# A change to a kernel

A Trainium2 kernel in raw Bass. Each change is traced through the code before it is run; then its result is given, and at the end why.

## The inputs

From the reference program:

~~~python
D_MODEL = 1024
BATCH = 1
SEQ = 1024
DEPTH = 1
DEC_BATCH = 8
DEC_SEQ = 16
PAST_LEN = 512
CHUNK = 64
Q_BLOCK = 128
EPS = 1e-6
M_HEAD_DIM = 64
M_INNER = D_MODEL
M_HEADS = M_INNER // M_HEAD_DIM
M_GROUPS = 4
M_HPG = M_HEADS // M_GROUPS
M_STATE = 128
CONV_W = 4
CONV_DIM = M_INNER + 2 * M_GROUPS * M_STATE
SB_HEAD_DIM = 64
SB_HEADS = D_MODEL // SB_HEAD_DIM
SB_WIDTH = SB_HEADS * SB_HEAD_DIM
SB_SCALE = SB_HEAD_DIM ** -0.5
D_FF = -(-8 * D_MODEL // (3 * 256)) * 256
PLE_DIM = 256
OFF_Z = 0
OFF_XBC = OFF_Z + M_INNER
OFF_DT = OFF_XBC + CONV_DIM
OFF_Q = OFF_DT + M_HEADS
OFF_K = OFF_Q + SB_WIDTH
OFF_V = OFF_K + SB_WIDTH
OFF_GA = OFF_V + SB_WIDTH
OFF_GB = OFF_GA + D_MODEL
IN_COLS = OFF_GB + D_MODEL
kernel_name = "ssd_stickbreaking_gated_hybrid_step"
~~~

The reference program's inputs, by name, type and shape:

~~~text
x_prompt: float32 [1, 1024, 1024]
x_sample: float32 [8, 16, 1024]
cache_k: float32 [1, 8, 16, 512, 64]
cache_v: float32 [1, 8, 16, 512, 64]
state_conv: float32 [1, 8, 3, 2048]
state_ssm: float32 [1, 8, 16, 64, 128]
p_prompt: float32 [1, 1, 1024, 256]
p_sample: float32 [1, 8, 16, 256]
norm_mix_g: float32 [1, 1024]
w_in: float32 [1, 1024, 8208]
conv_w: float32 [1, 4, 2048]
conv_b: float32 [1, 2048]
dt_bias: float32 [1, 16]
a_log: float32 [1, 16]
d_skip: float32 [1, 16]
mnorm_g: float32 [1, 1024]
w_a: float32 [1, 1024, 1024]
w_b: float32 [1, 1024, 1024]
w_out: float32 [1, 1024, 1024]
norm_ffn_g: float32 [1, 1024]
w_gate: float32 [1, 1024, 2816]
w_up: float32 [1, 1024, 2816]
w_down: float32 [1, 2816, 1024]
norm_ple_g: float32 [1, 1024]
w_ple_gate: float32 [1, 1024, 1024]
w_ple: float32 [1, 256, 1024]
final_norm_g: float32 [1024]
~~~

## The kernel

This version passes the check below. Parts that the changes do not touch are left out, as marked.

~~~python
import numpy as np
from contextlib import ExitStack
import concourse.bass as bass
from concourse import mybir
from concourse.alu_op_type import AluOpType as ALU
F32 = mybir.dt.float32
F32R = mybir.dt.float32r
BF16 = mybir.dt.bfloat16
ACT = mybir.ActivationFunctionType
ds = bass.ds
D, SEQ, NB, TD, PAST = 1024, 1024, 8, 16, 512
EPS = 1e-6
NEG = -1e30
P = 128
KT = D // P
# ... lines 16 to 19 left out
PT = SEQ // P
# ... lines 21 to 23 left out
FT = DFF // P
# ... lines 25 to 35 left out
HEAD = 4
# ... lines 37 to 40 left out
class Steps:
# ... lines 42 to 51 left out
    def end(self, passes):
        assert self.pos == self.per, (self.pos, self.per)
# ... lines 54 to 66 left out
        self.S = S
    def load(self, sp, u0, per, i, src):
        S = self.S
# ... lines 70 to 73 left out
        S = self.S
# ... lines 75 to 78 left out
        S = self.S
# ... lines 80 to 83 left out
def product_block(S, pe, slot, acc, rhs, rb, ready, free, kts=KT, more=None):
    if ready is not None:
# ... lines 86 to 92 left out
    for k in range(kts):
        for w, a in ((hi, a_hi), (hi, a_lo), (lo, a_hi)):
            last = pe.matmul(acc[:, 0:RBN], w[:, k, :], a[:, k, rows],
                             start=(n == 0), stop=(n == 3 * kts - 1 and more is None))
            n += 1
    if more is not None:
        last = more()
# ... lines 100 to 111 left out
def stage_prologue(nc, S, A, first_tiles):
    with ExitStack() as ctx:
        def sb(name, shape, dt=F32):
            return ctx.enter_context(nc.sbuf_tensor(name, shape, dt))
# ... lines 116 to 132 left out
        with nc.Block() as block:
            @block.sync
            def _(sp):
                def rows_in(r):
                    src = A.x_prompt[0, r * P:(r + 1) * P, :] if r < PT else A.x_sample.rearrange("b t d -> (b t) d")
# ... lines 138 to 157 left out
            def _(pool):
# ... lines 159 to 163 left out
                def fill(t, v):
                    link(pool.memset(t, v))
                def sel(out, in_, op, fill_, base, pattern, cm):
                    link(pool.affine_select(out=out, in_=in_, compare_op=op, fill=fill_, base=base,
                                            pattern=pattern, channel_multiplier=cm))
                fill(S.ident[:, :], 0.0)
                sel(S.ident[:, :], S.ident[:, :], ALU.not_equal, 1.0, 0, [[-1, P]], 1)
                fill(S.ones[:, :], 1.0)
# ... lines 172 to 177 left out
                fill(S.tmp[:, :], 0.0)
# ... lines 179 to 181 left out
                for h, m in ((0, mask_f), (1, mask_g)):
                    v = m[:, :].rearrange("p (b s) -> p b s", s=TD)
                    fill(m[:, :], 1.0)
# ... lines 185 to 188 left out
                for j in range(2):
                    fill(S.mask_s[j][:, :], NEG)
# ... lines 191 to 193 left out
            def _(act):
# ... lines 195 to 198 left out
                act.nop().then_inc(S.o_read, HEAD)
# ... lines 200 to 218 left out
                for r, later in enumerate(((5,), (6, 7), (8,))):
# ... lines 220 to 228 left out
            def _(dve):
                for s in (S.lo_done, S.acc_read_v, S.tp_drained, S.p_done, S.dve_steps.sem):
# ... lines 231 to 245 left out
                for g, (r0, r1) in enumerate(groups):
# ... lines 247 to 271 left out
                    for k in range(KT):
                        last = pe.transpose(pt[r % 3][:, k, :], x_rows[r][:, k * P:(k + 1) * P], S.ident[:, :])
                    last.then_inc(x_t, 1)
                pe.wait_ge(vec_in, 6 * 16)
                pe.transpose(pv[:, :], vec_rows[:, :], S.ident[0:V_ALL, 0:V_ALL]).then_inc(vec_t, 1)
def double_units():
    out = []
    for t in range(PT):
        n = (t + 1) * P
        top = max(0, n - n % 512 if n % 512 else n - 512)
# ... lines 282 to 290 stand in the diff
    if DU[d][0] == "s":
        j = DU[d][1]
        return [("new", j, 0, 0, P, True, False), ("old", j, 0, 0, PAST, False, True)]
    _, t, s0, n, first, final = DU[d]
# ... lines 295 to 307 stand in the diff
def left_of(u):
    return UNITS[u][2]
def before_on_left(u):
    return max((m for m in range(u) if left_of(m) == left_of(u)), default=None)
def fill_slots(blocks):
    out = [[] for _ in range(SLOTS)]
    n = blocks * KT
    for q in range(n):
        at = out[q * SLOTS // n]
        m, k = q // KT, q % KT
        if at and at[-1][0] == m:
            at[-1] = (m, at[-1][1], k + 1)
        else:
            at.append((m, k, k + 1))
    return out
FILL = {False: fill_slots(12), True: fill_slots(6)}
def block_slot(last, m):
    return next(n for n, at in enumerate(FILL[last]) if any(x[0] == m and x[2] == KT for x in at))
def block_steps(last):
    out = [[] for _ in range(STEPS)]
    for m in range(6 if last else 12):
        out[block_slot(last, m) // 2].append(m)
    return out
BLOCKS_AT = {last: block_steps(last) for last in (False, True)}
def rows_slots(last):
    out = [[] for _ in range(SLOTS)]
    if not last:
        for m in range(6):
            out[block_slot(False, m) + 1].append(("kv"[m // 3], m % 3))
    return out
ROWS_AT = {last: rows_slots(last) for last in (False, True)}
# ... lines 339 to 352 stand in the diff
NTP = len(TP[False])
TP_PAIRS = len(KV) + NTP * (NH // 2 - 1) + len(TP[True])
STAGE_OF = (1, 0, 1, 0, 1, 0, None, None, None, 0, 1, 0)
class Turn:
    def __init__(self, i, par, last=False):
# ... lines 358 to 368 stand in the diff
        sem = S.sem
        q_hi, q_lo = sb("q_hi", [P, ROWS], F32R), sb("q_lo", [P, ROWS], F32R)
        k_hi = [sb(f"k_hi{n}", [P, ROWS], F32R) for n in range(2)]
        k_lo = [sb(f"k_lo{n}", [P, ROWS], F32R) for n in range(2)]
        k_new = [sb(f"k_new{n}", [P, P]) for n in range(2)]
        q_diag = sb("q_diag", [P, NB, 2, TD])
        stage = [sb(f"qkv_stage{n}", [P, RBN]) for n in range(2)]
        kv_out = [sb(f"kv_out{n}", [P, 3, P]) for n in range(2)]
        v_rows = S.v_rows
        keep = [sb(f"keep{n}", [P, 512]) for n in range(2)]
        wgt = [sb(f"wgt{n}", [P, 512]) for n in range(4)]
        left = [sb(f"left{n}", [P, SEQ + 1]) for n in range(2)]
        w_t = [sb(f"w_t{n}", [P, 4, P]) for n in range(4)]
        kc = sb("k_cache", [P, 4, 4, 2, HD])
        vc = sb("v_cache", [P, 4, 2, 4, HD])
        kc_t = sb("k_cache_t", [P, 4, PAST])
        o_t = sb("o_t", [P, ROWS])
        o_s = sb("o_sample", [P, P])
        gate = [sb(f"gate{n}", [P, RBN]) for n in range(2)]
        def bank(name):
# ... lines 389 to 396 stand in the diff
        new_done, packed, zeroed, v_turned = sem("new_done"), sem("packed"), sem("zeroed"), sem("v_turned")
        k_out = A.new_k_prompt[0, 0], A.new_k_sample[0]
        v_out = A.new_v_prompt[0, 0], A.new_v_sample[0]
        PRE_BLOCKS, PRE_TILES = 9, 3
        def b_end(i, m):
            return HEAD + b0 + PRE_BLOCKS + 12 * i + m + 1
        def pre_end(m):
            return HEAD + b0 + m + 1
        def pre_tp(ev):
            return HEAD + KV.index(ev) + 1
        def turns(fori):
            with fori(0, N // 2 - 1) as q:
                for par in range(2):
                    yield Turn(2 * q + par, par)
            yield Turn(N - 2, 0)
            yield Turn(N - 1, 1, True)
# ... lines 413 to 417 left out
        with nc.Block() as block:
            @block.sync
            def _(sp):
                for s in (o_stored, *kv_stored, *gate_stored):
                    sp.nop().then_inc(s, DMA_HEAD)
                def cache_k(i, j, free):
                    if free is not None:
# ... lines 425 to 429 left out
                def cache_v(t, j):
                    sp.wait_ge(S.av_done, t.unit(U_OLD[0]) if j else HEAD + NU * t.i)
# ... lines 432 to 435 left out
                def store_rows(p, m, drained):
                    sp.wait_ge(S.tp_drained, drained)
# ... lines 438 to 449 left out
                def store_gate(t, rb):
                    sp.wait_ge(S.acc_read_a, b_end(t.i, (0 if t.last else 6) + rb))
# ... lines 452 to 462 left out
                for j, (p, n) in enumerate(((1, 1), (0, 2), (1, 3))):
                    for m in range(3):
                        if j < 2:
                            store_rows(0, 3 * j + m, pre_tp(KV[3 * j + m]))
                    S.W.load(sp, u0 + 4 + j, 4, 0, tiles(p, n))
                for t in turns(sp.Fori):
                    for s in range(STEPS):
                        if s == 0:
                            cache_v(t, 0)
                        for ev in ROWS_AT[t.last][2 * s] + ROWS_AT[t.last][2 * s + 1]:
                            store_rows(t.i + 1, KV.index(ev), t.tp(ev))
                        for m in BLOCKS_AT[t.last][s]:
                            if m // 3 == (0 if t.last else 2):
# ... lines 476 to 488 stand in the diff
            @block.tensor
            def _(pe):
                def product(block, tile, m, k0, k1):
                    a, slot, rb = acc[block % 2], (u0 + tile) % 2, m % 3
                    hi, lo = [w[slot][:, :].rearrange("p (k c) -> p k c", k=KT) for w in (S.w_hi, S.w_lo)]
                    rows = slice(rb * RBN, (rb + 1) * RBN)
                    for k in range(k0, k1):
                        for n, (w, x) in enumerate(((hi, S.R0_hi), (hi, S.R0_lo), (lo, S.R0_hi))):
                            last = pe.matmul(a[:, 0:RBN], w[:, k, :], x[:, k, rows],
                                             start=(k == 0 and n == 0), stop=(k == KT - 1 and n == 2))
                    if k1 == KT:
                        last.then_inc(S.acc_done, 1)
                def fill(t, slot):
                    for m, k0, k1 in FILL[t.last][slot]:
                        if k0 == 0:
                            pe.wait_ge(S.lo_done, HEAD + u0 + PRE_TILES + 4 * t.i + m // 3 + 1)
                            pe.wait_ge(S.acc_read_a, b_end(t.i, m) - 2)
                        product(b0 + PRE_BLOCKS + m, PRE_TILES + m // 3, m, k0, k1)
                def turn_rows(ev, n, staged, free):
                    pe.wait_ge(S.acc_read_a, staged)
# ... lines 509 to 524 stand in the diff
                    for s in range(4):
                        last = pe.transpose(out[:, s * P:(s + 1) * P], kc[:, b % 4, s, :, :].rearrange("p h d -> p (h d)"), S.ident[:, :])
                    last.then_inc(S.tp_done, 1)
                def scores(t, d):
                    pe.wait_ge(S.gg_done, HEAD + NU * t.i + 2 * d)
                    if DU[d][0] == "p":
                        _, r, s0, n, first, final = DU[d]
                        if first and r % 3 == 0:
                            pe.wait_ge(packed, 6 * t.i + 3 + r // 3 + 1)
                        cut = s0 + n > r * P
                        for m, (q, k) in enumerate(((q_hi, k_hi), (q_lo, k_hi), (q_hi, k_lo))):
# ... lines 536 to 546 left out
                    j = DU[d][1]
# ... lines 548 to 552 left out
                    pe.wait_ge(S.tp_drained, t.tp(("cache", 4 * j + 3)))
# ... lines 554 to 558 left out
                def transposes(t, d):
                    for u in (2 * d, 2 * d + 1):
                        kind, n = UNITS[u][0], UNITS[u][4]
                        pe.wait_ge(S.pw_done, t.unit(u))
                        out = open_tp(t, ("w", u))
                        w = wgt[u % 4]
                        for c in range(n // P):
                            src = w[:, c:PAST:4] if kind == "old" else w[:, c * P:(c + 1) * P]
                            last = pe.transpose(out[:, c * P:(c + 1) * P], src, S.ident[:, :])
                        last.then_inc(S.tp_done, 1)
                def values(t, d):
                    u = 2 * d
                    pe.wait_ge(S.tp_drained, t.tp(("w", u + 1)))
                    o = ob[o_bank(d) % 2]
                    w0, w1 = w_t[u % 4], w_t[u % 4 + 1]
                    if DU[d][0] == "p":
                        _, r, s0, n, first, final = DU[d]
                        if first:
                            pe.wait_ge(S.o_read, HEAD + NO * t.i + o_bank(d) - 1)
                        for c in range(n // P):
                            for h, w in enumerate((w0, w1)):
                                last = pe.matmul(o[64 * h:64 * h + 64, 0:P],
                                                 v_rows[t.par][:, s0 // P + c, 64 * h:64 * h + 64], w[:, c, :],
                                                 start=(first and c == 0), stop=(final and c == n // P - 1))
                                if c == n // P - 1:
                                    last.then_inc(S.av_done, 1)
                        return
                    pe.wait_ge(S.o_read, HEAD + NO * t.i + o_bank(d) - 1)
                    pe.matmul(o[:, 0:P], w0[:, 0, :], v_rows[t.par][:, PT, :], start=True, stop=False).then_inc(S.av_done, 1)
                    pe.wait_ge(vc_in, 128 * t.i + 64 * (DU[d][1] + 1))
                    for c in range(4):
                        for b in range(4):
                            last = pe.matmul(o[32 * b:32 * b + 32, 0:P], w1[:, c, 32 * b:32 * b + 32],
                                             vc[:, b, :, c, :], start=False, stop=(c == 3))
                    last.then_inc(S.av_done, 1)
                def turn_o(t, j):
                    pe.wait_ge(S.o_read, HEAD + NO * t.i + O_BANKS.index(("s", j)) + 1)
                    out = open_tp(t, ("o", j))
                    pe.transpose(out[:, 0:P], o_s[:, :], S.ident[:, :]).then_inc(S.tp_done, 1)
                def pre_rows(m):
                    ev = KV[m]
                    turn_rows(ev, None, pre_end(m), HEAD + m - 1)
                for m in range(PRE_BLOCKS):
                    pe.wait_ge(S.lo_done, HEAD + u0 + m // 3 + 1)
                    pe.wait_ge(S.acc_read_a, HEAD + b0 + m - 1)
                    product(b0 + m, m // 3, m, 0, KT)
                    if 1 <= m <= 6:
                        pre_rows(m - 1)
                for t in turns(pe.Fori):
# ... lines 608 to 625 stand in the diff
                    cols = slice(rb * RBN, (rb + 1) * RBN)
                    act.activation((q_hi if kind == "q" else k_hi[par])[:, cols], src, ACT.Copy)
                    if rb == 2 and kind == "k":
                        act.activation(k_new[par][:, :], src[:, 2 * P:3 * P], ACT.Copy).then_inc(new_done, 1)
                    if rb == 2 and kind == "q":
                        act.wait_ge(zeroed, 1)
                        for h in range(2):
                            half = slice(64 * h, 64 * h + 64)
                            act.activation(q_diag[half, :, h, :], src[half, 2 * P:3 * P].rearrange("p (b t) -> p b t", t=TD),
                                           ACT.Copy).then_inc(new_done, 1)
                    act.activation(buf[:, :], src, ACT.Copy).then_inc(S.acc_read_a, 1)
                def pre_block(m):
                    act.wait_ge(S.acc_done, pre_end(m))
                    src, buf = acc[(b0 + m) % 2][:, 0:RBN], stage[m % 2]
                    if 2 <= m < 8:
                        act.wait_ge(S.tp_done, pre_tp(KV[m - 2]))
# ... lines 642 to 648 left out
                def copy_block(t, m):
                    act.wait_ge(S.acc_done, b_end(t.i, m))
# ... lines 651 to 664 left out
                    elif m < 6:
                        act.wait_ge(packed, n + min(m - 1, 3))
                        act.wait_ge(S.tp_done, t.tp(KV[m - 2]))
                    elif m < 11:
                        act.wait_ge(S.tp_done, t.tp(("v", 2)))
# ... lines 670 to 675 left out
                def last_block(t, m):
# ... lines 677 to 679 left out
                    act.wait_ge(S.acc_done, b_end(t.i, m))
# ... lines 681 to 683 left out
                def copy_block_gate(t, rb):
                    act.wait_ge(S.acc_done, b_end(t.i, rb))
# ... lines 686 to 693 left out
                def sigmoids(t, u):
                    n = UNITS[u][4]
                    act.wait_ge(S.z_done, t.unit(u))
                    act.wait_ge(S.p_done, t.unit(u) - 2)
                    act.activation(keep[u % 2][:, 0:n], zb[u % 2][:, 0:n], ACT.Sigmoid, scale=-SB_SCALE)\
                       .then_inc(S.kk_done, 1)
                    if u >= 4:
                        act.wait_ge(S.tp_done, t.tp(("w", u - 4)))
                    act.activation(wgt[u % 4][:, 0:n], zb[u % 2][:, 0:n], ACT.Sigmoid, scale=SB_SCALE)\
                       .then_inc(S.gg_done, 1)
                def read_o(t, d):
                    act.wait_ge(S.av_done, t.unit(2 * d + 1))
                    if o_bank(d) == 0:
                        act.wait_ge(o_stored, DMA_HEAD + 16 * t.i)
                    kind, r = DU[d][:2]
                    src = ob[o_bank(d) % 2]
                    if kind == "p":
                        act.activation(o_t[:, r * P:(r + 1) * P], src[:, 0:P], ACT.Copy).then_inc(S.o_read, 1)
                    else:
                        if r == 1:
                            act.wait_ge(S.tp_done, t.tp(("o", 0)))
                        act.activation(o_s[:, :], src[:, 0:P], ACT.Copy).then_inc(S.o_read, 1)
                for m in range(PRE_BLOCKS):
                    pre_block(m)
                    if m % 3 == 2:
                        S.W.split_hi(act, u0 + 2 + m // 3, 4, 0, pre_end(m))
                for t in turns(act.Fori):
                    for s in range(STEPS):
# ... lines 722 to 729 stand in the diff
                            else:
                                copy_block(t, m)
                            if m % 3 == 2:
                                S.W.split_hi(act, u0 + PRE_TILES + 2 + m // 3, 4, t.i, b_end(t.i, m))
            @block.vector
            def _(dve):
                def low(buf, kind, rb, par, staged):
                    cols = slice(rb * RBN, (rb + 1) * RBN)
                    dve.wait_ge(S.acc_read_a, staged)
                    hi, lo = (q_hi, q_lo) if kind == "q" else (k_hi[par], k_lo[par])
                    dve.tensor_tensor(lo[:, cols], buf[:, :], hi[:, cols].bitcast(F32), ALU.subtract).then_inc(packed, 1)
                def drain_rows(p, par, ev, src, done):
                    kind, x = ev
                    m = KV.index(ev)
                    dve.wait_ge(S.tp_done, done)
                    dve.wait_ge(kv_stored[m % 2], DMA_HEAD + kv_before(p, m))
                    rows = src[:, 0:RBN].rearrange("p (r c) -> p r c", c=P)
                    if kind == "v":
                        dve.tensor_copy(v_rows[par][:, 3 * x:3 * x + 3, :], rows).then_inc(v_turned, 1)
                        dve.wait_ge(v_turned, 3 * p + x + 1)
                        dve.tensor_copy(kv_out[m % 2][:, :, :], v_rows[par][:, 3 * x:3 * x + 3, :])\
                           .then_inc(S.tp_drained, 1)
# ... lines 752 to 758 stand in the diff
                        return
                    dve.wait_ge(S.tp_done, t.tp(ev))
                    if kind == "cache":
                        dve.wait_ge(S.z_done, t.unit(U_OLD[0]) if x >= 4 else HEAD + NU * t.i)
                        dve.tensor_copy(kc_t[:, x % 4, :], src[:, :]).then_inc(S.tp_drained, 1)
                    elif kind == "w":
                        dve.wait_ge(S.av_done, t.unit(x) - 4)
                        c = UNITS[x][4] // P
                        dve.tensor_copy(w_t[x % 4][:, 0:c, :], src[:, 0:c * P].rearrange("p (c m) -> p c m", c=c))\
                           .then_inc(S.tp_drained, 1)
                    else:
                        if x == 0:
                            dve.wait_ge(o_stored, DMA_HEAD + 16 * t.i)
                        for h in range(2):
                            cols = slice(SEQ + 64 * x, SEQ + 64 * x + 64)
                            ins = dve.tensor_copy(
                                o_t[64 * h:64 * h + 64, cols].rearrange("p (b t) -> p b t", t=TD),
                                src[64 * h:64 * h + 64, 0:P].rearrange("p (b h t) -> p b h t", h=2, t=TD)[:, :, h, :])
                            if h == 1:
                                ins.then_inc(S.tp_drained, 1)
                def scan(t, u):
                    n, first = UNITS[u][4:6]
                    c0, c1 = turn_columns(u)
                    dve.wait_ge(S.kk_done, t.unit(u))
                    prev = before_on_left(u)
                    if first:
                        dve.wait_ge(S.pw_done, HEAD + NU * t.i if prev is None else t.unit(prev))
                    else:
                        dve.wait_ge(S.p_done, t.unit(prev))
                    lf = left[left_of(u)]
                    k = keep[u % 2]
                    dve.tensor_tensor_scan(rev(lf, c0, c1), rev(k, 0, n), rev(k, 0, n),
                                           lf[:, c1:c1 + 1], ALU.mult, ALU.bypass).then_inc(S.p_done, 1)
                dve.memset(q_diag[:, :, :, :], 0.0).then_inc(zeroed, 1)
                for n in range(2):
                    dve.memset(left[n][:, SEQ:SEQ + 1], 1.0)
                for m in range(PRE_BLOCKS):
                    if m // 3 != 1:
                        low(stage[m % 2], "q" if m >= 6 else "k", m % 3, 0, pre_end(m))
                    if 1 <= m <= 6:
                        drain_rows(0, 0, KV[m - 1], tp[(m - 1) % 2], pre_tp(KV[m - 1]))
                    if m % 3 == 2:
                        S.W.split_lo(dve, u0 + 2 + m // 3, 4, 0, pre_end(m))
                for t in turns(dve.Fori):
# ... lines 803 to 821 stand in the diff
                            if m % 3 == 2:
                                S.W.split_lo(dve, u0 + PRE_TILES + 2 + m // 3, 4, t.i, b_end(t.i, m))
            @block.gpsimd
            def _(pool):
                for t in turns(pool.Fori):
                    for u in range(NU):
                        n = UNITS[u][4]
                        c0, c1 = turn_columns(u)
                        pool.wait_ge(S.gg_done, t.unit(u))
                        pool.wait_ge(S.p_done, t.unit(u))
# ... lines 832 to 834 left out
def stage_steps(nc, S, A):
    with ExitStack() as ctx:
        def sb(name, shape, dt=F32):
            return ctx.enter_context(nc.sbuf_tensor(name, shape, dt))
        def bank(name):
            return ctx.enter_context(nc.psum_tensor(name, [P, 512], F32))
# ... lines 841 to 845 left out
        tb, sums, ends, batch = bank("dt_rows"), bank("sums"), bank("ends"), bank("batch_ends")
# ... lines 847 to 849 left out
        with nc.Block() as block:
            @block.tensor
            def _(pe):
# ... lines 853 to 856 left out
                n = PT * NH
# ... lines 858 to 881 left out
            def _(dve):
# ... lines 883 to 895 left out
                dve.tensor_copy(dt_t[:, 0:D].rearrange("p (h d) -> p h d", h=NH),
                                S.dta[:, PT, :].unsqueeze(2).to_broadcast([P, NH, HD])).then_inc(dve_s, 1)
# ... lines 898 to 906 left out
for _c in range(PT):
    SSD_TP += [("rows", _c + 1), ("h0", _c)]
SSD_TP.append("state")
# ... lines 910 to 915 left out
def stage_ssd(nc, S, A, b0, ba0, u0, t0, tiles, next_tiles):
    BPI, PER = 24, 8
    HC = HPG * HD
    with ExitStack() as ctx:
        def sb(name, shape, dt=F32):
            return ctx.enter_context(nc.sbuf_tensor(name, shape, dt))
        def bank(name):
            return ctx.enter_context(nc.psum_tensor(name, [P, 512], F32))
# ... lines 924 to 950 left out
        acc = [bank("sacc0"), bank("sacc1")]
        tp = [bank("stp0"), bank("stp1")]
        al, cbb, stb, yy = bank("decay_rows"), bank("cb"), bank("states"), bank("ys")
# ... lines 954 to 963 left out
        S.y_stored = y_st
        def b_end(i, n):
            return HEAD + b0 + BPI * i + n + 1
        def a_end(i, n):
            return HEAD + ba0 + BPI * i + n + 1
        def tpv(i, ev):
            return HEAD + t0 + NTP2 * i + SSD_TP.index(ev) + 1
        def channels(i):
            return ((0, 2, i * HC), (2, 1, D + i * NS), (3, 1, D + NG * NS + i * NS))
        with nc.Block() as block:
            @block.sync
            def _(sp):
# ... lines 976 to 989 left out
                def body(i, first, last):
# ... lines 991 to 1005 left out
                    sp.wait_ge(S.tp_drained, tpv(i, "tail"))
# ... lines 1007 to 1013 left out
                    sp.wait_ge(S.tp_drained, tpv(i, "state"))
# ... lines 1015 to 1032 left out
                sp.wait_ge(S.tp_drained, tpv(NG - 1, "tail"))
# ... lines 1034 to 1039 left out
            def _(pe):
# ... lines 1041 to 1047 left out
                def open_tp(i, ev):
                    n = SSD_TP.index(ev)
                    pe.wait_ge(S.tp_drained, HEAD + t0 + NTP2 * i + n - 1)
                    return tp[n % 2]
# ... lines 1052 to 1067 left out
                def back(i, c):
# ... lines 1069 to 1075 left out
                    if c < PT:
                        pe.wait_ge(h_done, PT * i + i + c + 1)
# ... lines 1078 to 1086 left out
                    pe.wait_ge(S.tp_drained, tpv(i, ("h0", NB - 1)))
# ... lines 1088 to 1093 left out
                    pe.wait_ge(h_done, PT * i + i + PT + 1)
# ... lines 1095 to 1141 left out
                def rest(i):
# ... lines 1143 to 1150 left out
                    for c in range(RT):
                        product(i, 15 + c)
                        if c < PT:
# ... lines 1154 to 1164 left out
            def _(act):
                act.nop().then_inc(e_done, START)
                def split(i, j):
                    S.W.split_hi(act, u0 + j + 2, PER, i, b_end(i, 3 * j + 2))
                def copy_block(i, n):
                    act.wait_ge(S.acc_done, b_end(i, n))
# ... lines 1171 to 1223 left out
                def body(i, first):
                    for n in range(15):
# ... lines 1226 to 1230 left out
                        if n in SILU_AT:
                            silu_sig(i, SILU_AT.index(n))
# ... lines 1233 to 1248 left out
            def _(dve):
# ... lines 1250 to 1255 left out
                def drain(i, ev):
                    dve.wait_ge(S.tp_done, tpv(i, ev))
                    return tp[SSD_TP.index(ev) % 2]
                def split(i, j):
                    S.W.split_lo(dve, u0 + j + 2, PER, i, b_end(i, 3 * j + 2))
# ... lines 1261 to 1270 left out
                def conv(i, m):
# ... lines 1272 to 1279 left out
                    for t in range(4):
                        for out, src in ((p_out, p_in[:, t:t + SEQ]), (s_out, s_in[:, :, t:t + TD])):
# ... lines 1282 to 1287 left out
                            if t == 3 and out is s_out:
# ... lines 1289 to 1291 left out
                def tails(i):
# ... lines 1293 to 1296 left out
                    src = drain(i, "tail")
                    dve.wait_ge(tail_st, DMA_HEAD + 96 * i)
                    dve.tensor_copy(tail_t[:, :, :].rearrange("r q c -> r (q c)"), src[0:n, :]).then_inc(S.tp_drained, 1)
                def rows(i, c):
                    src = drain(i, ("rows", c))
# ... lines 1302 to 1306 left out
                    dve.tensor_copy(b_rows[c % 2][:, :], src[:, HC:HC + NS]).then_inc(S.tp_drained, 1)
                def decays(i, c):
# ... lines 1309 to 1313 left out
                    dve.tensor_tensor(cbm[:, :], cbb[:, 0:P], (S.tri if c < PT else S.tri_s)[:, :], ALU.mult)
# ... lines 1315 to 1339 left out
                def keep_h0(i, b):
                    src = drain(i, ("h0", b))
                    if b == 0:
                        dve.wait_ge(y_read, START + RT * i)
                    dve.tensor_copy(h0_t[b][:, :], src[:, 0:2 * P]).then_inc(S.tp_drained, 1)
# ... lines 1345 to 1357 left out
                def sample_states(i):
                    outputs(i, PT)
# ... lines 1360 to 1362 left out
                    src = drain(i, "state")
                    dve.wait_ge(state_st, DMA_HEAD + 32 * i)
                    dve.tensor_copy(state_out[:, :, :].rearrange("p q n -> p (q n)"), src[:, 0:2 * P])\
                       .then_inc(S.tp_drained, 1)
                    for r in range(4):
                        dve.wait_ge(st_done, START + 12 * i + PT + r + 1)
# ... lines 1369 to 1381 left out
                def body(i, first):
                    steps.body(i, SSD_STEPS)
                    src = drain(i, "hist")
                    dve.wait_ge(xl_done, START + i)
                    dve.tensor_copy(xp[:, :, XW:].rearrange("p q (b s) -> p q b s", b=NB)[:, :, :, 0:PAD],
                                    src[:, :].rearrange("p (q n) -> p q n", q=4)[:, :, 0:NB * PAD]
                                    .rearrange("p q (b s) -> p q b s", s=PAD))\
                       .then_inc(S.tp_drained, 1)
# ... lines 1390 to 1396 left out
                    dve.wait_ge(S.tp_drained, tpv(i, "hist"))
# ... lines 1398 to 1406 left out
                    for c in range(RT):
                        mix(i, c)
                        if c < PT:
# ... lines 1410 to 1414 left out
                        if c < PT:
                            outputs(i, c)
                            advance(i, c)
                        if c == PT - 1:
                            dve.tensor_tensor(b_blk[:, :, :], b_rows[PT % 2][:, :].unsqueeze(1).to_broadcast([P, 2, NS]),
# ... lines 1420 to 1429 left out
            def _(pool):
                pool.nop().then_inc(silu_z, START)
                pool.nop().then_inc(silu_done, START)
                with pool.Fori(0, NG) as i:
                    for m, q in enumerate(SSD_ORDER):
# ... lines 1435 to 1441 left out
def tools(nc, S, ctx, tag):
    def sb(name, shape, dt=F32):
        return ctx.enter_context(nc.sbuf_tensor(f"{tag}_{name}", shape, dt))
    def bank(name):
        return ctx.enter_context(nc.psum_tensor(f"{tag}_{name}", [P, 512], F32))
    def sem(name):
        return S.sem(f"{tag}_{name}")
    return sb, bank, sem
# ... lines 1450 to 1465 left out
def stage_attention_out(nc, S, A, b0, bv0, u0, tiles, next_tiles):
    with ExitStack() as ctx:
        sb, bank, sem = tools(nc, S, ctx, "a")
# ... lines 1469 to 1472 left out
        acc = [bank(f"acc{n}") for n in range(6)]
# ... lines 1474 to 1477 left out
        S.part_stored = stored
        with nc.Block() as block:
# ... lines 1480 to 1506 left out
            def _(pe):
# ... lines 1508 to 1511 left out
                for k in range(KT):
                    pe.wait_ge(lo_done, k + 1)
                    for n in range(6):
                        hi, lo = parts[n // 3]
                        for m, (w, a) in enumerate(((hi, S.R1_hi), (hi, S.R1_lo), (lo, S.R1_hi))):
# ... lines 1517 to 1558 left out
def stage_merge(nc, S, A, b0, bv0, u0, tiles, next_tiles):
    with ExitStack() as ctx:
        sb, bank, sem = tools(nc, S, ctx, "b")
# ... lines 1562 to 1564 left out
        acc = [bank(f"acc{n}") for n in range(6)]
# ... lines 1566 to 1622 left out
def stage_out(nc, S, A, b0, bv0, u0, tiles, next_tiles):
    with ExitStack() as ctx:
        sb, bank, sem = tools(nc, S, ctx, "c")
# ... lines 1626 to 1629 left out
        acc = [bank("acc0"), bank("acc1")]
        x_in, stored = [sem("x_in0"), sem("x_in1")], [sem("st0"), sem("st1")]
        S.x_stored = stored
        hi_done, lo_done, sq_done, ss_done, col_done, zeroed = (
            sem("hi"), sem("lo"), sem("sq"), sem("ss"), sem("col"), sem("zeroed"))
        with nc.Block() as block:
            @block.sync
            def _(sp):
                for s in stored:
                    sp.nop().then_inc(s, DMA_HEAD)
                def x_cols(i, j):
                    cols = ds((2 * i + j) * P, P)
                    sp.dma_start(xr[j][:, 0:PT, :], A.x_prompt[0].rearrange("(r p) c -> p r c", p=P)[:, :, cols])\
                      .then_inc(x_in[j], 16)
                    sp.dma_start(xr[j][:, PT, :], A.x_sample.rearrange("b t c -> (b t) c")[:, cols])\
# ... lines 1645 to 1719 left out
def stage_ffn(nc, S, A, b0, bv0, u0, next_tiles):
    N = FT // 2
    with ExitStack() as ctx:
        sb, bank, sem = tools(nc, S, ctx, "f")
# ... lines 1724 to 1730 left out
        acc = [bank(f"acc{n}") for n in range(6)]
        ssum = bank("ssum")
# ... lines 1733 to 1742 left out
        def blk_last(d, rb):
            return 12 + 36 * (N - 1) + 3 * d + rb + 1
        def slot(part, n):
            return ({"up0": 0, "down": 6, "up1": 30}[part] + n) % 6
        with nc.Block() as block:
# ... lines 1748 to 1751 left out
            def _(sp):
# ... lines 1753 to 1756 left out
                with sp.Fori(0, N - 1) as i:
# ... lines 1758 to 1761 left out
                u = u0 + 4 + 6 * (N - 1)
                for j, t in enumerate([down_tile(A, N - 1, 0), down_tile(A, N - 1, 1)] + list(next_tiles)):
                    S.W.load(sp, u + j, 2, 0, t)
            @block.tensor
            def _(pe):
# ... lines 1767 to 1806 left out
                with pe.Fori(1, N) as i:
# ... lines 1808 to 1812 left out
                down(N)
            @block.scalar
            def _(act):
# ... lines 1816 to 1838 left out
                with act.Fori(1, N) as i:
# ... lines 1840 to 1851 left out
                b = HEAD + b0 + 12 + 36 * (N - 1)
                u = u0 + 4 + 6 * (N - 1) + 2
# ... lines 1854 to 1865 left out
            def _(dve):
# ... lines 1867 to 1898 left out
                def down(i, final=False):
                    b = HEAD + b0 + 12 + 36 * (i - 1) + (0 if final else 6)
                    for n in range(24):
# ... lines 1902 to 1905 left out
                        if final and n >= LAG:
                            low_last(n - LAG)
# ... lines 1908 to 1910 left out
                        if n % 12 == 11:
                            if not final:
                                S.W.split_lo(dve, u0 + 8 + n // 12, 6, i - 1, b + n + 1)
                            else:
                                if n == 23:
                                    for m in range(24 - LAG, 24):
                                        low_last(m)
                                S.W.split_lo(dve, u0 + 4 + 6 * (N - 1) + 2 + n // 12, 2, 0, b + n + 1)
                LAG = 3
                def low_last(n):
                    d, cols = n // 3, rb_cols(n % 3)
                    dve.wait_ge(hi_done, 6 * N + n + 1)
# ... lines 1923 to 1942 left out
                with dve.Fori(1, N) as i:
# ... lines 1944 to 1950 left out
                down(N, final=True)
# ... lines 1952 to 1966 left out
def stage_ple(nc, S, A, b0, bv0, u0):
    with ExitStack() as ctx:
        sb, bank, sem = tools(nc, S, ctx, "p")
# ... lines 1970 to 1975 left out
        acc = [bank(f"acc{n}") for n in range(6)]
        tp = [bank(f"tp{n}") for n in range(2)]
# ... lines 1978 to 1980 left out
        N = KT
        with nc.Block() as block:
            @block.sync
            def _(sp):
                sp.dma_start(pr[:, 0:PT, :], A.p_prompt[0, 0].rearrange("(r p) c -> p r c", p=P)).then_inc(p_in, 16)
                sp.dma_start(pr[:, PT, :], A.p_sample[0].rearrange("b t c -> (b t) c")).then_inc(p_in, 16)
                with sp.Fori(0, N - 2) as i:
# ... lines 1988 to 1990 left out
            def _(pe):
                for rb in range(NRB):
                    if rb >= 1:
                        pe.wait_ge(var_done, rb)
                    pe.matmul(tp[0][:, 0:RBN], S.ones[:, :], S.ss[:, rb_cols(rb)], start=True, stop=True)\
# ... lines 1996 to 1998 left out
                for m in range(6):
                    if m >= 2:
                        pe.wait_ge(plo_done, m - 1)
                    for r in range(3):
                        last = pe.transpose(tp[m % 2][:, r * P:(r + 1) * P],
# ... lines 2004 to 2007 left out
                with pe.Fori(0, N) as i:
# ... lines 2009 to 2014 left out
            def _(act):
# ... lines 2016 to 2018 left out
                for m in range(6):
                    act.wait_ge(pt_done, m + 1)
                    act.activation(p_hi[:, m % 2, rb_cols(m // 2)], tp[m % 2][:, 0:RBN], ACT.Copy).then_inc(phi_done, 1)
# ... lines 2022 to 2029 left out
                with act.Fori(0, N - 1) as i:
                    body(i, False)
                body(N - 1, True)
            @block.vector
            def _(dve):
                dve.nop().then_inc(mul_done, START)
                for rb in range(NRB):
                    dve.wait_ge(sum_done, rb + 1)
                    dve.tensor_scalar(rstd[:, rb_cols(rb)], tp[0][:, 0:RBN], 1.0 / D, EPS, ALU.mult, ALU.add)\
                       .then_inc(var_done, 1)
                for m in range(6):
                    dve.wait_ge(phi_done, m + 1)
                    cols = rb_cols(m // 2)
                    dve.tensor_tensor(p_lo[:, m % 2, cols], tp[m % 2][:, 0:RBN], p_hi[:, m % 2, cols].bitcast(F32),
# ... lines 2044 to 2066 left out
                with dve.Fori(0, N - 1) as i:
                    body(i, False)
                body(N - 1, True)
def stage_final(nc, S, A):
    with ExitStack() as ctx:
        sb, bank, sem = tools(nc, S, ctx, "end")
# ... lines 2073 to 2080 left out
        with nc.Block() as block:
            @block.sync
            def _(sp):
                sp.dma_start(gain[:, :], A.final_norm_g.unsqueeze(0).to_broadcast([P, D])).then_inc(gain_in, 16)
                for r in range(RT):
                    sp.wait_ge(out_done, r + 1)
                    dst = A.y_prompt[0, r * P:(r + 1) * P, :] if r < PT else A.y_sample.rearrange("b t d -> (b t) d")
# ... lines 2088 to 2128 left out
def hybrid_step(nc, A):
    S = Store()
    with ExitStack() as ctx:
        def sb(name, shape, dt=F32):
            return ctx.enter_context(nc.sbuf_tensor(name, shape, dt))
        def sem(name):
            return ctx.enter_context(nc.semaphore(name))
        S.sem = sem
        S.W = WeightStream(S)
        def dram(name):
            return nc.dram_tensor(name, (KT, P, ROWS), F32).ap()
        S.d_gate_a, S.d_gate_b, S.d_o, S.d_y, S.d_part, S.d_x = [
            dram(n) for n in ("s_gate_a", "s_gate_b", "s_o", "s_y", "s_attention_part", "s_x")]
        S.acc_done, S.acc_read_a, S.acc_read_v = sem("acc_done"), sem("acc_read_a"), sem("acc_read_v")
        S.hi_done, S.lo_done, S.raw_in = sem("w_hi_done"), sem("w_lo_done"), [sem("raw_in0"), sem("raw_in1")]
        S.z_done, S.tp_done, S.av_done = sem("z_done"), sem("tp_done"), sem("av_done")
        S.kk_done, S.gg_done, S.o_read = sem("keep_done"), sem("grab_done"), sem("o_read")
        S.tp_drained, S.p_done, S.pw_done = sem("tp_drained"), sem("left_done"), sem("weights_done")
        S.dve_steps = Steps(sem("dve_steps"))
        S.raw = [sb(f"w_raw{n}", [P, D]) for n in range(2)]
        S.w_hi = [sb(f"w_hi{n}", [P, D], F32R) for n in range(2)]
        S.w_lo = [sb(f"w_lo{n}", [P, D], F32R) for n in range(2)]
        S.R0_hi, S.R0_lo = sb("operand0_hi", [P, KT, ROWS], F32R), sb("operand0_lo", [P, KT, ROWS], F32R)
        S.ident, S.ones = sb("ident", [P, P]), sb("ones", [P, P])
        S.ident_b, S.mask_p = sb("ident_bf16", [P, P], BF16), sb("mask_prompt", [P, P], BF16)
        S.mask_s = [sb(f"mask_sample{n}", [P, P], BF16) for n in range(2)]
        S.tri, S.tri_s, S.same_batch = sb("tri", [P, P]), sb("tri_sample", [P, P]), sb("same_batch", [P, P])
        S.vec = sb("vectors", [P, V_ALL])
        S.dt_bias, S.a_log, S.d_heads, S.d_chan = sb("dt_bias", [P, NH]), sb("a_log", [P, NH]), sb("d_heads", [P, NH]), sb("d_chan", [P, KT])
        S.heads = sb("head_values", [P, 5, RT, NH])
        S.dt, S.dta, S.dsum, S.dt_end, S.chunk_decay = [S.heads[:, n, :, :] for n in range(5)]
        S.batch_decay = sb("batch_decay", [P, KT, NB])
# ... lines 2161 to 2186 left out
        S.o_in = [sem(f"o_in{n}") for n in range(4)]
        S.stream = ctx.enter_context(nc.sbuf_tensor("stream", [P, 4, XP_COLS], F32))
        stage_ssd(nc, S, A, b, ba, u, t0, ssd_tiles, four(b_t))
        u, b = u + 8 * NG, b + 8 * NRB * NG
        S.ss = ctx.enter_context(nc.sbuf_tensor("sq_sums", [P, ROWS], F32))
# ... lines 2192 to 2229 left out
~~~

## The check

Each version is built for the chip and then run in the instruction-level simulator with its race detector on. The run must end, and the outputs must be finite and agree with the reference within bounds. A version can fail by a data race, a semaphore race, a deadlock, NaN or inf, wrong values, a read of memory that it has not written, or a refusal by the build. The simulator fills memory that was never written with NaN and refuses most reads of bytes that still belong to an earlier tile. The race detector takes semaphore waits and drains, with what follows from them, as order. Queue order serves between TensorE's matmuls and transposes, except in the row-tile case below; on another engine it does not order a compute instruction's write after an earlier compute instruction's read, whatever the distance. It also counts as data races, when nothing orders them, two engines on one PSUM bank and 32-partition quadrant, reads included; two matmuls from different row tiles of one tiling mode into one bank and quadrant; and two Pool instructions in which different Q7 cores both read or both write the same 16 partitions, the cores being counted from each operand's start partition. A wait on an engine's compute instruction covers its earlier compute instructions. Most reads of SBUF or PSUM bytes last written under another tensor's name are refused, padding included.

## Change 1, to the kernel above

~~~diff
--- before.py
+++ after.py
@@ -282,9 +282,9 @@
         out.append(("p", t, top, n - top, True, top == 0))
         if top:
             out.append(("p", t, 0, top, False, True))
-        if t == 4:
-            out.append(("s", 0))
-    return out + [("s", 1)]
+        if t in (4, 6):
+            out.append(("s", (t - 4) // 2))
+    return out
 DU = double_units()
 ND = len(DU)
 def units_of(d):
@@ -295,13 +295,14 @@
     return [("p", t, h, s0, n, first, final) for h in range(2)]
 UNITS = [u for d in range(ND) for u in units_of(d)]
 NU = len(UNITS)
-STEPS = ND + 2
+LAG = 3
+STEPS = ND + LAG
 SLOTS = 2 * STEPS
 S_AT = [d for d in range(ND) if DU[d][0] == "s"]
 U_OLD = [2 * d + 1 for d in S_AT]
-CACHE_AT = {1: 0, 2: 1, 3: 2, 4: 3, 8: 4, 9: 5, 10: 6, 11: 7}
-TURN_AT = {S_AT[0] + 3: 0, S_AT[1] + 2: 1}
-O_BANKS = [("p", t) for t in range(5)] + [("s", 0)] + [("p", t) for t in range(5, PT)] + [("s", 1)]
+CACHE_AT = {0: 0, 1: 1, 2: 2, 3: 3, 8: 4, 9: 5, 10: 6, 11: 7}
+TURN_AT = {d + LAG + 1: j for j, d in enumerate(S_AT)}
+O_BANKS = [("p", t) for t in range(5)] + [("s", 0), ("p", 5), ("p", 6), ("s", 1), ("p", 7)]
 NO = len(O_BANKS)
 def o_bank(d):
     return O_BANKS.index(DU[d][:2])
@@ -339,14 +340,14 @@
 def tp_events(last):
     ev = []
     for s in range(STEPS):
-        ev += ROWS_AT[last][2 * s]
-        if 0 <= s - 1 < ND:
-            ev += [("w", 2 * s - 2), ("w", 2 * s - 1)]
-        ev += ROWS_AT[last][2 * s + 1]
         if s in CACHE_AT:
             ev.append(("cache", CACHE_AT[s]))
         if s in TURN_AT:
             ev.append(("o", TURN_AT[s]))
+        ev += ROWS_AT[last][2 * s]
+        ev += ROWS_AT[last][2 * s + 1]
+        if 0 <= s - 1 < ND:
+            ev += [("w", 2 * s - 2), ("w", 2 * s - 1)]
     return ev
 KV = [(x, rb) for x in "kv" for rb in range(3)]
 TP = {last: tp_events(last) for last in (False, True)}
@@ -358,11 +359,13 @@
         self.i, self.par, self.last = i, par, last
     def tp(self, ev):
         return HEAD + len(KV) + NTP * self.i + TP[self.last].index(ev) + 1
+    def bank_free(self, ev):
+        return self.tp(ev) - (3 if TP[self.last].index(ev) >= 2 else 2)
     def unit(self, u):
         return HEAD + NU * self.i + u + 1
 def stage_pairs(nc, S, A, b0, u0, tiles, next_tiles):
     N = NH // 2
-    assert NTP % 2 == 0 and NO % 2 == 0 and NU % 4 == 0 and N % 2 == 0, (NTP, NO, NU)
+    assert NTP % 3 == 2 and NO % 2 == 0 and NU % 4 == 0 and N % 2 == 0, (NTP, NO, NU)
     with ExitStack() as ctx:
         def sb(name, shape, dt=F32):
             return ctx.enter_context(nc.sbuf_tensor(name, shape, dt))
@@ -389,8 +392,9 @@
             return ctx.enter_context(nc.psum_tensor(name, [P, 512], F32))
         acc = [bank("acc0"), bank("acc1")]
         zb = [bank("z0"), bank("z1")]
-        tp = [bank("tp0"), bank("tp1")]
-        ob = [bank("o0"), bank("o1")]
+        tp = [bank("tp0"), bank("tp1"), bank("tp2")]
+        both = bank("o")
+        ob = [both[:, n * P:(n + 1) * P] for n in range(2)]
         kc_in, vc_in, o_stored = sem("kc_in"), sem("vc_in"), sem("o_st")
         kv_stored = [sem(f"kv_st{n}") for n in range(2)]
         gate_stored = [sem(f"gt_st{n}") for n in range(3)]
@@ -476,13 +480,14 @@
                                 store_gate(t, m % 3)
                             if m % 3 == 2:
                                 weight(t, m // 3)
-                        if s == 5:
+                        if s == 4:
                             cache_k(t.i, 1, t.tp(("cache", 3)))
                         if s == 9:
                             cache_v(t, 1)
                         if s == 12 and not t.last:
                             cache_k(t.i + 1, 0, t.tp(("cache", 7)))
                     sp.wait_ge(S.tp_drained, t.tp(("o", 1)))
+                    sp.wait_ge(S.o_read, HEAD + NO * (t.i + 1))
                     sp.dma_start(S.d_o[ds(t.i, 1)].rearrange("a p n -> (a p) n"), o_t[:, :]).then_inc(o_stored, 16)
                 for s, n in ((kv_stored[0], KV0), (kv_stored[1], KV1), (o_stored, 16), *((g, 16) for g in gate_stored)):
                     sp.wait_ge(s, DMA_HEAD + N * n)
@@ -509,16 +514,16 @@
                     pe.wait_ge(S.tp_drained, free)
                     m = KV.index(ev)
                     src = stage[m % 2] if n is None else stage[STAGE_OF[m]]
-                    out = tp[(m if n is None else n) % 2]
+                    out = tp[m % 2 if n is None else n % 3]
                     for r in range(3):
                         last = pe.transpose(out[:, r * P:(r + 1) * P], src[:, r * P:(r + 1) * P], S.ident[:, :])
                     last.then_inc(S.tp_done, 1)
                 def rows_of(t, slot):
                     for ev in ROWS_AT[t.last][slot]:
-                        turn_rows(ev, TP[t.last].index(ev), b_end(t.i, KV.index(ev)), t.tp(ev) - 2)
+                        turn_rows(ev, TP[t.last].index(ev), b_end(t.i, KV.index(ev)), t.bank_free(ev))
                 def open_tp(t, ev):
-                    pe.wait_ge(S.tp_drained, t.tp(ev) - 2)
-                    return tp[TP[t.last].index(ev) % 2]
+                    pe.wait_ge(S.tp_drained, t.bank_free(ev))
+                    return tp[TP[t.last].index(ev) % 3]
                 def cache_t(t, b):
                     pe.wait_ge(kc_in, 512 * t.i + 256 * (b // 4 + 1))
                     out = open_tp(t, ("cache", b))
@@ -608,18 +613,18 @@
                     for s in range(STEPS):
                         if s < ND:
                             scores(t, s)
-                        fill(t, 2 * s)
-                        rows_of(t, 2 * s)
-                        if 0 <= s - 2 < ND:
-                            values(t, s - 2)
-                        if 0 <= s - 1 < ND:
-                            transposes(t, s - 1)
-                        fill(t, 2 * s + 1)
-                        rows_of(t, 2 * s + 1)
+                        if 0 <= s - LAG < ND:
+                            values(t, s - LAG)
                         if s in CACHE_AT:
                             cache_t(t, CACHE_AT[s])
                         if s in TURN_AT:
                             turn_o(t, TURN_AT[s])
+                        fill(t, 2 * s)
+                        rows_of(t, 2 * s)
+                        fill(t, 2 * s + 1)
+                        rows_of(t, 2 * s + 1)
+                        if 0 <= s - 1 < ND:
+                            transposes(t, s - 1)
             @block.scalar
             def _(act):
                 def evict_qk(src, buf, kind, rb, par):
@@ -722,8 +727,8 @@
                         if s < ND:
                             sigmoids(t, 2 * s)
                             sigmoids(t, 2 * s + 1)
-                        if 0 <= s - 2 < ND and (DU[s - 2][0] == "s" or DU[s - 2][5]):
-                            read_o(t, s - 2)
+                        if 0 <= s - LAG < ND and (DU[s - LAG][0] == "s" or DU[s - LAG][5]):
+                            read_o(t, s - LAG)
                         for m in BLOCKS_AT[t.last][s]:
                             if t.last:
                                 last_block(t, m)
@@ -752,7 +757,7 @@
                     else:
                         dve.tensor_copy(kv_out[m % 2][:, :, :], rows).then_inc(S.tp_drained, 1)
                 def drain(t, ev):
-                    src = tp[TP[t.last].index(ev) % 2]
+                    src = tp[TP[t.last].index(ev) % 3]
                     kind, x = ev
                     if kind in "kv":
                         drain_rows(t.i + 1, 1 - t.par, ev, src, t.tp(ev))
@@ -803,19 +808,17 @@
                     for s in range(STEPS):
                         if s < ND:
                             scan(t, 2 * s)
-                        for ev in ROWS_AT[t.last][2 * s]:
-                            drain(t, ev)
-                        if s < ND:
-                            scan(t, 2 * s + 1)
-                        if 0 <= s - 1 < ND:
-                            drain(t, ("w", 2 * s - 2))
-                            drain(t, ("w", 2 * s - 1))
-                        for ev in ROWS_AT[t.last][2 * s + 1]:
-                            drain(t, ev)
                         if s in CACHE_AT:
                             drain(t, ("cache", CACHE_AT[s]))
                         if s in TURN_AT:
                             drain(t, ("o", TURN_AT[s]))
+                        if s < ND:
+                            scan(t, 2 * s + 1)
+                        for ev in ROWS_AT[t.last][2 * s] + ROWS_AT[t.last][2 * s + 1]:
+                            drain(t, ev)
+                        if 0 <= s - 1 < ND:
+                            drain(t, ("w", 2 * s - 2))
+                            drain(t, ("w", 2 * s - 1))
                         for m in BLOCKS_AT[t.last][s]:
                             if not t.last and m // 3 in (0, 3):
                                 low(stage[STAGE_OF[m]], "kvgq"[m // 3], m % 3, 1 - t.par, b_end(t.i, m))
~~~

### Trace

1. Hunks in order.
- `double_units`: sample double unit 1 moves from the end to after t=6.
- Constants: `LAG = 3`, `STEPS = ND + LAG`, new `CACHE_AT`, `TURN_AT`, `O_BANKS`.
- `tp_events`: order within a step becomes cache, o, rows, w.
- `bank_free`, and assert `NTP % 3 == 2`: waits on `tp_drained` for three banks.
- Banks: `tp` gets a third bank; `ob` becomes two 128-column halves of one bank `o`.
- sync: `cache_k` for j=1 at s==4; an added `o_read` wait before the `d_o` store.
- tensor: `% 3` indices; the step body is reordered, values at s-3.
- scalar: `read_o` at s-LAG.
- vector: `% 3`, and drains in the new event order.

2. Tables. For t=0..3, `top` is 0, so one entry each; t=4..7 give two. DU is p0..p3 (d=0..3), p4 (4,5), s0 (6), p5 (7,8), p6 (9,10), s1 (11), p7 (12,13). ND=14, NU=28, STEPS=17, SLOTS=34, S_AT=[6,11], TURN_AT={10:0, 15:1}, NO=10. `O_BANKS` lists p0..p4, s0, p5, p6, s1, p7, the same order as DU. Non-last events: 6 rows + 28 w + 8 cache + 2 o = 44, and 44 % 3 = 2. All asserts hold.

3. Is `bank_free` right across turns? n=0 uses bank 0, last used by the previous turn's n=42; the wait is for 44i-1 drained beyond the base, which is events 0..42. n=1 uses bank 1, last n=43; the wait is for 44i, all of them. n=2 uses bank 2, last n=41; index 3 less 3 gives 44i. In the first turn the prologue used banks 0 and 1 by `m % 2`: n=0 waits for 5 pre-drains (KV 4, bank 0) and n=1 for 6. `return self.tp(ev) - (3 if TP[self.last].index(ev) >= 2 else 2)` closes it. The bank count is acc 2, z 2, tp 3, o 1 = 8, which fits.

4. Do PE and the vector engine see events in the TP order? PE: cache, turn_o, rows 2s, rows 2s+1, transposes(s-1). Vector: cache, o, both rows lists, w. Both match `tp_events`. The w drain waits `S.av_done, t.unit(x) - 4`: for x=2s-2 this needs unit 2s-6, which is values(s-3), issued earlier in PE's step s. No cycle there.

5. The shared bank `o`. Each half is 128 fp32 columns of a 512-column bank, so both halves lie in one bank and all four quadrants. First, accumulation: a group's `start=True` clears the written bits for the other half also, but PE runs groups one after another (p4a, p4b, then s0), and a finished group is not added to again. The PSUM page of the Trainium skill says `first_mm` clears bits and not data, so the older half keeps its values. Numbers survive.

6. Is ACT's read of one half ordered before PE's write of the other? values waits `pe.wait_ge(S.o_read, HEAD + NO * t.i + o_bank(d) - 1)`. For d=1, o_bank=1, the wait is HEAD+10i: it covers the previous turn's reads, not read_o(0). That count allowed one outstanding read when the halves were separate banks. read_o(0) is `act.activation(o_t[:, r * P:(r + 1) * P], src[:, 0:P], ACT.Copy).then_inc(S.o_read, 1)` with src `ob[0]`; values(1) writes `ob[1]`.

7. Can another wait stand in? PE between values(0) (step 3) and values(1) (step 4): cache 3, slots 6 and 7, transposes(2), scores(4).
- scores(4) waits `gg_done` for 8 units of the turn, the sigmoids of units 0..7. ACT step 3 runs sigmoids(6), sigmoids(7), then read_o(0), so that increment comes before the read.
- Fill: block m ends in slot (8m+7)*34//96: 2, 5, 8, 10, 13, 16... and starts in slot 0, 2, 5, 8, 11... No block starts in slots 6 or 7, so no `acc_read_a` wait there.
- Rows: m=1 lands in slot 6 and waits `acc_read_a` for block 1, copied by ACT in step 5//2 = 2, before read_o(0).
- transposes(2) waits `pw_done` units 4 and 5, and `tp_drained`; these rest on sigmoids of step 2 and earlier drains. The drain of w(3) that values(1) wants is from vector step 2.
- `packed` in scores is for r % 3 == 0 with `first`; d=4 is r=4, so it is not taken.
Nothing printed puts read_o(0) before values(1). Part of scores is left out (536 to 546), but its only printed reader side is the z banks.

8. Consequence: TensorE writes bank `o` while ScalarE may read it, same quadrants. The PSUM page of the Trainium skill makes this a `PSUM_COLLISION` whether or not the columns are disjoint, and the check counts it as a data race. It arises in the first turn at step 4, and again at later steps where the step's last ACT block copy is not waited for.

9. CACHE_AT against the moved s1. s1 is d=11, so PE runs scores(11) at the start of step 11, with j=1, and waits `pe.wait_ge(S.tp_drained, t.tp(("cache", 4 * j + 3)))`, that is cache 7. `CACHE_AT` puts cache 7 at step 11, and `cache_t(t, CACHE_AT[s])` stands after `scores(t, s)` on PE. `tp_drained` cannot reach that count until the vector engine has drained cache 7, which waits `tp_done` from that very transpose. For s0, scores(6) wants cache 3 from step 3, which is fine. Before the change s1 was the last unit, behind step 11. So PE stands still in the first turn at step 11 on every schedule.

10. Remaining places. `cache_k` j=1 at s==4 waits for cache 3 transposed (step 3): satisfied. `cache_v(t, 1)` at s==9 waits `av_done` for unit 13, values(6) in PE step 9: satisfied. turn_o(0) at step 10 wants 6 reads; read_o(6) is in ACT step 9: satisfied. The added `o_read` wait before the store asks for HEAD+10(i+1), all ten reads of the turn, and orders the final ACT writes of `o_t`. The q copies' guards (651 to 675) are left out in part and not judged.

11. Weighing. Two faults stand: the unordered bank sharing in `o`, met at step 4 of the first turn, and the PE wait on cache 7, met at step 11 of that turn. The race rests on a missing order, independent of timing for a detector that goes by waits, and is reached first; the hang is certain but later. The forecast is that the run is stopped by a data race on PSUM bank `o` between PE values(1) and ACT read_o(0), with a hang behind it should the detector report only at the end.

Verdict before the run: it fails with a data race (chance of passing: 2 in 100).

### Result

The version failed with a data race.

~~~text
PsumBankConflict: PSUM bank conflict (core 0): PE WRITE(o) and the earlier Activation READ(o) both use PSUM bank 7, partitions 0-31, and nothing orders them: the earlier instruction is Activation instruction #65 and engine PE is only synchronized with Activation instructions through #64.
Prior Instruction I-5239 : ACT Activation wait:S[o_st]>=R[Activation_tmp_5236] out=[dt.float32@o_t_set:[[1152, 128], [1, 128]]] in=[dt.float32@o_set:[[512, 128], [1, 128]], 0, 1, 0] func=ActivationFunctionType.Copy  update:S[o_read]++1
Current Instruction I-1914 :  PE Matmult wait:S[o_read]>=R[PE_tmp_1911] out=[dt.float32@o_set+128:[[512, 64], [1, 128]]] in=[dt.float32@w_t2_set:[[512, 128], [1, 128]], dt.float32@v_rows0_set:[[1152, 128], [1, 64]]] start_tensor_calc=True stop_tensor_calc=False tile_size=(128, 64) tile_position=(0, 0) 
~~~

## Trying a fix

Steps 6 to 8 found it: I-5239 is read_o(0) on `ob[0]`, Activation #65; I-1914 is values(1) at `o_set+128`, synchronized only through #64. Both `o_read` waits must count every earlier group's read. Step 9's cache 7 deadlock needs drains before step 11.

~~~diff
--- before.py
+++ after.py
@@ -301,5 +301,5 @@
 S_AT = [d for d in range(ND) if DU[d][0] == "s"]
 U_OLD = [2 * d + 1 for d in S_AT]
-CACHE_AT = {0: 0, 1: 1, 2: 2, 3: 3, 8: 4, 9: 5, 10: 6, 11: 7}
+CACHE_AT = {0: 0, 1: 1, 2: 2, 3: 3, 7: 4, 8: 5, 9: 6, 10: 7}
 TURN_AT = {d + LAG + 1: j for j, d in enumerate(S_AT)}
 O_BANKS = [("p", t) for t in range(5)] + [("s", 0), ("p", 5), ("p", 6), ("s", 1), ("p", 7)]
@@ -580,5 +580,5 @@
                         _, r, s0, n, first, final = DU[d]
                         if first:
-                            pe.wait_ge(S.o_read, HEAD + NO * t.i + o_bank(d) - 1)
+                            pe.wait_ge(S.o_read, HEAD + NO * t.i + o_bank(d))
                         for c in range(n // P):
                             for h, w in enumerate((w0, w1)):
@@ -589,5 +589,5 @@
                                     last.then_inc(S.av_done, 1)
                         return
-                    pe.wait_ge(S.o_read, HEAD + NO * t.i + o_bank(d) - 1)
+                    pe.wait_ge(S.o_read, HEAD + NO * t.i + o_bank(d))
                     pe.matmul(o[:, 0:P], w0[:, 0, :], v_rows[t.par][:, PT, :], start=True, stop=False).then_inc(S.av_done, 1)
                     pe.wait_ge(vc_in, 128 * t.i + 64 * (DU[d][1] + 1))
~~~

Each group now starts after all earlier groups' reads; values(s-3) waits at most for ACT step s-1, so no cycle appears. Cache 4 at step 7 follows scores(6) and the load placed at s==4; cache 7 drains in step 10, before scores(11). Event counts and bank order stay at 44 and 44 % 3 = 2. The remaining risk is a left-out guard, such as the one for the q copies. Chance of passing: 83 in 100.

The patched version passed the check.

The pass confirms that the raised `o_read` waits order the halves of bank `o`, and that the new `CACHE_AT` completes all turns; no run showed the step 9 hang by itself, and the patched version was not run on a chip. The patch cures the fault. It gives up the overlap of one group's read with the next group's matmuls; with that, the second half of `o` buys nothing.

## Why change 1 failed

The deciding rule is bank and quadrant, not columns. The PSUM page of the Trainium skill reports a TensorE write against a ScalarE read there as `PSUM_COLLISION`, and the colliding read mostly gets wrong data, so the fault is real on a chip if the two overlap (not run). Before the change the same `- 1` was protected by separate banks `o0` and `o1`: it covered all reads but the newest, and that one was in the other bank.

The trace in hindsight. The forecast was right. Steps 5 to 8 decided it: bank sharing in 5, the short count HEAD+10i in 6, the search for a substitute wait in 7, the rule in 8. Recounted: `scores(t, 4)` covers the sigmoids of units 0 to 7; block ends 2, 5, 8, 10, 13, 16 and starts 0, 2, 5, 8, 11 hold; 44 events, 44 % 3 = 2. The result settles the doubt left by lines 536 to 546 in step 7. The hang in step 9 holds by the code but was not run, since the race stopped the version first. The patched version lacks it, with `10: 7` in `CACHE_AT`. Step 10 left the q copies' guards (651 to 675) unjudged; the patched version passed with them unchanged.

To carry over. When two PSUM buffers are merged into one bank, recount every reuse wait that left an access to one of them outstanding: disjoint columns do not separate the accesses of two engines to the same bank and quadrant, reads included.
